# A change to a kernel

A Trainium2 kernel in Tile. Each change is traced through the code before it is run; then its result is given, and at the end why.

## The inputs

From the reference program:

~~~python
D_MODEL = 1024
BATCH = 1
SEQ = 256
DEPTH = 2
HEAD_DIM = 64
ROPE_THETA = 10000.0
NORM_EPS = 1e-6
N_BRANCH = 4
BRANCH_W = 4 * HEAD_DIM
A_HEADS = 4
A_BLOCK = 256
A_TOPK = 3
B_HEADS = 4
B_CMP_LEN = 32
B_CMP_STRIDE = 16
B_CMP_HIDDEN = 256
B_SLC_LEN = 64
B_SLC_TOPN = 16
B_WINDOW = 512
C_HEADS = 4
D_HEADS = 4
D_PATTERNS = ((128, 1), (512, 4), (2048, 16))
GATHER_QBLOCK = 32
DENSE_QBLOCK = 128
IN_SIZES = (
    BRANCH_W, BRANCH_W, BRANCH_W, BRANCH_W,
    BRANCH_W, 6 * HEAD_DIM, BRANCH_W, 3 * B_HEADS,
    3 * BRANCH_W, BRANCH_W,
    3 * len(D_PATTERNS) * D_HEADS * HEAD_DIM, BRANCH_W,
    N_BRANCH * D_MODEL,
)
IN_WIDTH = sum(IN_SIZES)
kernel_name = 'hybrid_moba_nsa_stickbreak_dilated'
_drawn_inputs = setup_inputs
def setup_inputs(seed: int = 0) -> dict:
    key = jax.random.key(seed)
    ks = jax.random.split(key, 9)
    f32 = jnp.float32
    x = jax.random.normal(ks[0], (BATCH, SEQ, D_MODEL), f32)
    norm_w = 1.0 + 0.02 * jax.random.normal(ks[1], (DEPTH, D_MODEL), f32)
    w_in = jax.random.normal(ks[2], (DEPTH, D_MODEL, IN_WIDTH), f32) * D_MODEL ** -0.5
    nsa_cmp_pos = 0.02 * jax.random.normal(ks[3], (DEPTH, 2, B_CMP_LEN, HEAD_DIM), f32)
    nsa_cmp_w1 = jax.random.normal(ks[4], (DEPTH, 2, B_CMP_LEN * HEAD_DIM, B_CMP_HIDDEN), f32) * (B_CMP_LEN * HEAD_DIM) ** -0.5
    nsa_cmp_w2 = jax.random.normal(ks[5], (DEPTH, 2, B_CMP_HIDDEN, HEAD_DIM), f32) * B_CMP_HIDDEN ** -0.5
    w_up = jax.random.normal(ks[6], (DEPTH, N_BRANCH, BRANCH_W, D_MODEL), f32) * BRANCH_W ** -0.5
    w_out = jax.random.normal(ks[7], (DEPTH, D_MODEL, D_MODEL), f32) * D_MODEL ** -0.5
    final_norm_w = 1.0 + 0.02 * jax.random.normal(ks[8], (D_MODEL,), f32)
    return {'x': x, 'norm_w': norm_w, 'w_in': w_in, 'nsa_cmp_pos': nsa_cmp_pos,
            'nsa_cmp_w1': nsa_cmp_w1, 'nsa_cmp_w2': nsa_cmp_w2, 'w_up': w_up,
            'w_out': w_out, 'final_norm_w': final_norm_w}
def setup_inputs(seed=0):
    import zlib
    import numpy as np
    out = dict(_drawn_inputs(seed))
    spreads = {}
    factors = {'norm_w': 4.807, 'nsa_cmp_pos': 8.0, 'final_norm_w': 2.994}
    for name, (base, spread) in spreads.items():
        noise = np.random.default_rng([zlib.crc32(name.encode()), seed]).standard_normal(out[name].shape)
        drawn = base * np.exp(spread * noise) if base else spread * noise
        out[name] = __import__('jax').numpy.asarray(drawn.astype(out[name].dtype))
    for name, factor in factors.items():
        out[name] = (out[name] * factor).astype(out[name].dtype)
    return out
~~~

## The kernel

This version passes the check below. Parts that the changes do not touch are left out, as marked.

~~~python
from contextlib import ExitStack
import concourse.bass as bass
import concourse.tile as tile
from concourse import mybir
from concourse._compat import with_exitstack
F32 = mybir.dt.float32
F32R = mybir.dt.float32r
AF = mybir.ActivationFunctionType
ALU = mybir.AluOpType
S = 256
D = 1024
L = 2
HD = 64
KT = D // 128
NEG = -1e30
RAW_BUFS = 4
W_BUFS = 6
WMAX = 1072
N_QKV = 16
N_P1 = 6
# ... lines 21 to 35 stand in the diff
            it.append(("U", (i, c), 1))
    it += [("N", "o0", 2), ("N", "o1", 2), ("N2", ("o2", "o3"), 4)]
    return it
def chunk_cols():
    c = {"bq": COL["qb"], "aq": COL["qa"], "ak": COL["ka"], "av": COL["va"], "ga": COL["ga"],
         "gb": COL["gb"], "gc": COL["gc"], "gd": COL["gd"],
         "cq": COL["qc"], "ck": COL["kc"], "cv": COL["vc"]}
    for g in range(3):
# ... lines 44 to 53 stand in the diff
    vec = nc.vector
    act = nc.scalar.activation
    def sb(name, shape, dt=F32):
        return pool.tile(shape, dt, name=name)
    class Ring:
        def __init__(self, name, n, shape, dt=F32, p=pool):
            self.free = [p.tile(shape, dt, name=f"{name}{i}") for i in range(n)]
        def get(self):
            return self.free.pop(0)
        def put(self, t):
            self.free.append(t)
    iden = sb("iden", [128, 128])
    cosT = sb("cosT", [128, 2, 64])
    sinT = sb("sinT", [128, 2, 64])
    masks = sb("masks", [128, 5, 384])
    cmask = sb("cmask", [128, 2, 2, 16])
    pe = sb("pe", [128, L, 32])
    w2k = sb("w2k", [128, L, 2, 128])
    w2v = sb("w2v", [128, L, 2, 64])
    mhalf = sb("mhalf", [128, 1])
    zero = sb("zero", [128, 1])
    xt = sb("xt", [128, 2, D])
    hh = [sb(f"hh{i}", [128, KT, S], F32R) for i in range(2)]
    hl = [sb(f"hl{i}", [128, KT, S], F32R) for i in range(2)]
    wid = [sb(f"wid{i}", [128, 2, S]) for i in range(4)]
    widh = sb("widh", [128, 2, S], F32R)
    widl = sb("widl", [128, 2, S], F32R)
    ss = sb("ss", [128, 2, 5])
    rstd = sb("rstd", [128, 2])
    ms = sb("ms", [128, 2])
    hc = sb("hc", [64, 256])
    pc = sb("pc", [128, 2, 4, 32])
# ... lines 86 to 93 stand in the diff
    wl = Ring("wl", W_BUFS, [128, WMAX], F32R)
    qkv = Ring("qkv", N_QKV, [128, 512])
# ... lines 96 to 102 stand in the diff
    psS = Ring("psS", 2, [128, 512], F32, psum)
    psT = Ring("psT", 2, [128, 512], F32, psum)
    psO = psum.tile([128, 2, S], F32, name="psO")
    done = set()
    def rot(ring):
        t = ring.get()
        ring.put(t)
        return t
    items = []
    for l in range(L):
        for kind, name, n in layer_items():
            items.append((l, kind, name, n))
    halves = []
    half_src = {}
    n_reg = 0
    for l, kind, name, n in items:
        for j in range(n):
            if kind == "K":
                src, size = w_kvb[l, j], WMAX
            elif kind == "U":
                src, size = w_up[l, name[0], name[1]], 512
            else:
# ... lines 125 to 189 stand in the diff
        vec.tensor_reduce(out=ms[:, tt:tt + 1], in_=ss[:, tt, :], op=ALU.add, axis=mybir.AxisListType.X)
        nc.gpsimd.tensor_tensor(out=rstd[:, tt:tt + 1], in0=ms[:, tt:tt + 1], in1=mhalf, op=ALU.pow)
    def norm_scaled(tt, j, nw):
        t = qkv.get()
        vec.scalar_tensor_tensor(out=t, in0=xt[:, tt, 512 * j:512 * j + 512], scalar=rstd[:, tt:tt + 1],
                                 in1=nw[:, 512 * j:512 * j + 512], op0=ALU.mult, op1=ALU.mult)
        return t
    def norm_T(tt, j, t, l):
        b = rot(psT)
        for k in range(4):
            nc.tensor.transpose(b[:, 128 * k:128 * k + 128], t[:, 128 * k:128 * k + 128], iden)
        qkv.put(t)
        bv = b.rearrange("p (k t) -> p k t", k=4)
        o = slice(4 * j, 4 * j + 4), slice(128 * tt, 128 * tt + 128)
        nc.scalar.copy(hh[0][:, o[0], o[1]], bv)
        vec.tensor_tensor(out=hl[0][:, o[0], o[1]], in0=bv, in1=hh[0][:, o[0], o[1]].bitcast(F32),
                          op=ALU.subtract)
    def norm_a(tt, nw):
        norm_rstd(tt)
        return [norm_scaled(tt, j, nw) for j in range(2)]
    def norm_b(tt, ts, l):
        for j in range(2):
# ... lines 212 to 218 stand in the diff
            hi = his[h0 + k // 4][:, (k % 4) * w:(k % 4 + 1) * w]
            lo = los[h0 + k // 4][:, (k % 4) * w:(k % 4 + 1) * w]
            a, b = lhi[:, k, 128 * tt:128 * tt + 128], llo[:, k, 128 * tt:128 * tt + 128]
# ... lines 222 to 233 stand in the diff
        T = len(tts)
        t0 = tts[0]
        vec.tensor_tensor(out=t1[:, :n].rearrange("p (t h d) -> p t h d", t=T, h=nh),
                          in0=src.rearrange("p (t h d) -> p t h d", t=T, h=nh),
                          in1=cosT[:, t0:t0 + T, :].unsqueeze(2).to_broadcast([128, T, nh, 64]), op=ALU.mult)
        for i, tt in enumerate(tts):
            m = nh * 64
            vec.tensor_tensor(
                out=t2[:, i * m:(i + 1) * m].rearrange("p (h u d) -> p h u d", h=nh, u=2),
                in0=src[:, i * m:(i + 1) * m].rearrange("p (h u d) -> p h u d", h=nh, u=2)[:, :, ::-1, :],
# ... lines 244 to 249 stand in the diff
            for tt in range(2):
                nc.tensor.transpose(b[:, 256 * p + 128 * tt:256 * p + 128 * tt + 128],
                                    t[:, 256 * tt + 128 * p:256 * tt + 128 * p + 128], iden)
        copy_to(eng, dst, b)
    T_ = {}
    def post_rope(l, name, bank):
        t1, t2 = ropes(bank, 4, (0, 1))
        r = None
        if name == "bq":
            r = qkv.get()
            nc.scalar.copy(r, bank)
# ... lines 261 to 278 stand in the diff
        nc.scalar.copy(q, bank)
# ... lines 280 to 285 stand in the diff
        t = rope.get()
        act(out=t, in_=bank, func=AF.Tanh, scale=0.5)
        vec.scalar_tensor_tensor(out=wid[i].rearrange("p a b -> p (a b)"), in0=t, scalar=1.0, in1=bank,
                                 op0=ALU.add, op1=ALU.mult)
# ... lines 290 to 295 stand in the diff
        ts = []
        k = qkv.get()
        kt = qkv.get()
        kv = kt.rearrange("p (t s u d) -> p t s u d", t=2, s=2, u=2)
        for tt in range(2):
# ... lines 301 to 303 left out
            vec.tensor_tensor(
# ... lines 305 to 307 left out
                op=ALU.add)
            rope.put(t1)
# ... lines 310 to 316 stand in the diff
                nc.tensor.transpose(b[:, 256 * s + 128 * tt:256 * s + 128 * tt + 128],
                                    kt[:, 256 * tt + 128 * s:256 * tt + 128 * s + 128], iden)
        nc.scalar.copy(k, b)
# ... lines 320 to 326 stand in the diff
        bv = bank[:, 0:256].rearrange("p (b m u) -> p u m b", m=8, u=2)
        for br in range(2):
# ... lines 329 to 337 left out
        for br in range(2):
            xv = xk[:, 240 * br:240 * br + 240].rearrange("p (m b) -> p m b", b=15)
            c = 64 * br
            nc.scalar.copy(Xs[:, :, c:c + 15], xv)
            vec.tensor_tensor(out=Xs[:, :, c + 32:c + 47], in0=xv, in1=Xs[:, :, c:c + 15].bitcast(F32),
# ... lines 343 to 348 stand in the diff
        r, c = 32 * br, 64 * br
# ... lines 350 to 357 stand in the diff
        t_, u_ = t[0:64, 0:256], u[0:64, 0:256]
        nc.scalar.activation(out=t_, in_=hc, func=AF.Square)
        vec.tensor_scalar(out=t_, in0=t_, scalar1=0.044715, scalar2=1.0, op0=ALU.mult, op1=ALU.add)
        vec.tensor_tensor(out=t_, in0=t_, in1=hc, op=ALU.mult)
# ... lines 362 to 368 stand in the diff
        p1.put(u)
# ... lines 370 to 404 stand in the diff
        vec.reciprocal(out=m2[:, 0:8], in_=m1[:, 0:8])
        m2v = m2[:, 0:8].rearrange("p (a h) -> p a h", a=2)
        vec.tensor_tensor(out=m2v, in0=m2v, in1=sg[:, :, 0:4], op=ALU.mult)
        vec.tensor_tensor(out=pc[:, :, :, 0:16], in0=tv, in1=m2v.unsqueeze(3).to_broadcast([128, 2, 4, 16]), op=ALU.mult)
# ... lines 409 to 421 stand in the diff
        mm(b[:, 128:384], q[r:r + 64, qo + 128:qo + 256], k[r:r + 64, ko:ko + 256], start=True, stop=True)
        return b
    def score(b, p, g, mk, acc, first):
        for i, (c0, c1) in enumerate(((0, 128), (128, 384))):
# ... lines 426 to 430 left out
        pv = p[:, 0:384 * G].rearrange("p (g c) -> p g c", g=G)
        o = 2 * (G - 1)
        for i, (c0, c1) in enumerate(((0, 128), (128, 384))):
            act(out=pv[:, :, c0:c1], in_=pv[:, :, c0:c1], func=AF.Exp, bias=acc[:, o + i:o + i + 1], scale=-1.0,
                accum_out=acc[:, 8 + i:9 + i])
        vec.reciprocal(out=acc[:, 10:12], in_=den)
        if gate is not None:
            vec.tensor_tensor(out=acc[:, 10:12], in0=acc[:, 10:12], in1=gate, op=ALU.mult)
        for i, (c0, c1) in enumerate(((0, 128), (128, 384))):
# ... lines 440 to 453 left out
    def close_branch(l, i, scale):
        vec.scalar_tensor_tensor(out=wid[i].rearrange("p a b -> p (a b)"), in0=psO.rearrange("p a b -> p (a b)"),
                                 scalar=scale, in1=wid[i].rearrange("p a b -> p (a b)"), op0=ALU.mult, op1=ALU.mult)
        done.add((l, "wid", i))
    def vslice(v, tt, o):
# ... lines 459 to 477 stand in the diff
        b = mm_S(q, k, o, o, r)
# ... lines 479 to 489 stand in the diff
        if h == 3:
            qkv.put(q), qkv.put(k), qkv.put(v)
        yield from finish_head(l, 0, h, 1.0, NEXT[0])
    def head_b(l, h):
        q, k, v = T_[l, "bq"], T_[l, "bk"], T_[l, "bv"]
        r, o = 64 * (h % 2), 256 * (h // 2)
        ps, accs = [], []
        for s in range(2):
            b = mm_S(q, k, o, 256 * s, r)
            p, acc = p1.get(), small.get()
            score(b, p, 0, 0, acc, True)
# ... lines 501 to 519 stand in the diff
        if h == 3:
            qkv.put(q), qkv.put(k), qkv.put(v)
        yield from finish_head(l, 1, h, 1.0, NEXT[1])
    def head_c(l, h):
        q, k, v = T_[l, "cq"], T_[l, "ck"], T_[l, "cv"]
        r, o = 64 * (h % 2), 256 * (h // 2)
        b = mm_S(q, k, o, o, r)
        t, m, c = p1.get(), p1.get(), p1.get()
        vec.tensor_tensor(out=t[:, 0:384], in0=b[:, 0:384], in1=masks[:, 4, :], op=ALU.add)
        act(out=t[:, 0:384], in_=t[:, 0:384], func=AF.Tanh, scale=0.0625)
        vec.tensor_scalar(out=m[:, 0:384], in0=t[:, 0:384], scalar1=-0.5, scalar2=0.5, op0=ALU.mult, op1=ALU.add)
        nc.gpsimd.memset(c[:, 128:129], 1.0)
        nc.gpsimd.memset(c[:, 386:387], 1.0)
        for d0, n, c0 in ((0, 128, 0), (128, 256, 130)):
            vec.tensor_tensor_scan(out=c[:, c0:c0 + n][:, ::-1], data0=m[:, d0:d0 + n][:, ::-1],
                                   data1=zero.to_broadcast([128, n]), initial=1.0, op0=ALU.mult, op1=ALU.add)
        for d0, n, c0 in ((0, 128, 0), (128, 256, 130)):
# ... lines 537 to 546 stand in the diff
        if h == 3:
            qkv.put(q), qkv.put(k), qkv.put(v)
        yield from finish_head(l, 2, h, 0.5, NEXT[2])
    def head_d(l, h):
        r, o = 64 * (h % 2), 256 * (h // 2)
        p, acc = pd.get(), small.get()
        for g in range(3):
# ... lines 554 to 568 stand in the diff
            mm_PV(h, vslice(v, 0, 64 * h), vslice(v, 1, 64 * h), pts[g], g == 0, g == 2)
            ptr.put(pts[g])
        if h == 3:
            for g in range(3):
# ... lines 573 to 579 stand in the diff
    yacc = {}
    def post_merge(l, i, c, bank):
        t = tm.get()
# ... lines 583 to 591 stand in the diff
        for m in range(2):
            o = bank[:, 256 * m:256 * m + 256]
            for k in range(2):
                a, b = hi[:, k, 128 * m:128 * m + 128], lo[:, k, 128 * m:128 * m + 128]
# ... lines 596 to 607 stand in the diff
            y = yacc[c]
            vec.scalar_tensor_tensor(out=tf, in0=tf, scalar=1.0, in1=bank, op0=ALU.add, op1=ALU.mult)
# ... lines 610 to 616 left out
    def post_out(l, c, tt, bank):
        xs = xt[:, tt, 256 * c:256 * c + 256]
# ... lines 619 to 649 stand in the diff
                for j in range(2):
                    bank = pp.get()
# ... lines 652 to 683 left out
        elif kind == "W1":
# ... lines 685 to 688 left out
            def work():
                Xs = hh[1].rearrange("p a b -> p (a b)").rearrange("p (m c) -> p m c", c=128)
                for k in range(4):
# ... lines 692 to 697 stand in the diff
            bank = pp.get()
# ... lines 699 to 701 left out
        elif kind == "U":
            i, c = name
# ... lines 704 to 709 stand in the diff
        post_out(l, c, tt, bank)
        if c == 3:
# ... lines 712 to 787 stand in the diff
def _pack(inputs):
    import numpy as np
    w_in = np.asarray(inputs["w_in"])
    w1 = np.asarray(inputs["nsa_cmp_w1"])
# ... lines 792 to 803 left out
        for kind, name, n in layer_items():
# ... lines 805 to 831 left out
    pos = np.arange(S, dtype=f)
# ... lines 833 to 848 left out
    w2k = np.concatenate([w2[0], w2[0]], axis=-1)
    nw = np.concatenate([np.asarray(inputs["norm_w"]), np.asarray(inputs["final_norm_w"])[None]], axis=0)
# ... lines 851 to 857 left out
def kernel(**inputs):
# ... lines 859 to 866 left out
    for name in _INS:
        a = _np.ascontiguousarray(packed[name])
        arrays[f"{name}_dram"] = a
        args.append(nc.dram_tensor(f"{name}_dram", a.shape, _mybir.dt.from_np(a.dtype), kind="ExternalInput").ap())
    args.append(nc.dram_tensor("out_0_dram", (S, D), _mybir.dt.float32, kind="ExternalOutput").ap())
# ... lines 872 to 875 left out
~~~

## The check

Each version is built for the chip and then run in the instruction-level simulator with its race detector on. The run must end, and the outputs must be finite and agree with the reference within bounds. A version can fail by a data race, a semaphore race, a deadlock, NaN or inf, wrong values, a read of memory that it has not written, or a refusal by the build. The simulator fills memory that was never written with NaN and refuses most reads of bytes that still belong to an earlier tile. Tile gives a tile its slot at its first write; tiles of one tag take their slots in the order in which the code first writes them, while other ready work may be reordered; a deadlock over slots is found when the kernel is built.

## Change 1, to the kernel above

~~~diff
--- before.py
+++ after.py
@@ -21,15 +21,17 @@
 COL = dict(qa=0, ka=256, va=512, ga=768, qb=1024, kvb=1280, gb=1664, nsa=1920,
            qc=1932, kc=2188, vc=2444, gc=2700, qd=2956, kd=3724, vd=4492, gd=5260, merge=5516)
 def layer_items():
+    w1 = [("W1", (b, j), 1) for b in range(2) for j in range(4)]
+    ds = [("N", f"d{n}{g}", 2) for g in range(3) for n in "qkv"]
+    ts = [("T", "cq", 2), ("T", "ck", 2), ("N", "cv", 2), ("T", "gb", 2), ("T", "gc", 2), ("T", "gd", 2)]
     it = [("N2", ("bq", "aq"), 4), ("N", "ak", 2), ("N", "av", 2), ("T", "ga", 2), ("K", "bkv", 2),
           ("T1", "kcvc", 1)]
-    w1 = [("W1", (b, j), 1) for b in range(2) for j in range(4)]
-    ds = [("N", f"d{n}{g}", 2) for g in range(3) for n in "qkv"]
     for j in range(9):
-        it.append(ds[j])
+        if j < 6:
+            it.append(ts[j])
         if j < 8:
             it.append(w1[j])
-    it += [("T", "gb", 2), ("T", "cq", 2), ("T", "ck", 2), ("N", "cv", 2), ("T", "gc", 2), ("T", "gd", 2)]
+        it.append(ds[j])
     for i in range(4):
         for c in range(4):
             it.append(("M", (i, c), 2))
@@ -44,10 +46,124 @@
         for n in "qkv":
             c[f"d{n}{g}"] = COL[n + "d"] + 256 * g
     return c
+class Clock:
+    def __init__(self):
+        self.t = dict(pe=0.0, act=0.0, dve=0.0, pool=0.0, dma=0.0)
+        self.wr, self.rd = {}, {}
+    @staticmethod
+    def span(ap):
+        shape = ap.tensor.shape
+        row = 1
+        for n in shape[1:]:
+            row *= n
+        dims = ap.ap
+        p0 = ap.offset // row
+        lo = hi = ap.offset % row
+        for st, n in dims[1:]:
+            if st >= 0:
+                hi += st * (n - 1)
+            else:
+                lo += st * (n - 1)
+        return ap.tensor.name, (p0, p0 + dims[0][1], lo, hi + 1)
+    @staticmethod
+    def latest(book, key, sp):
+        m = 0.0
+        for (a, b, c, d), t in book.get(key, {}).items():
+            if t > m and a < sp[1] and sp[0] < b and c < sp[3] and sp[2] < d:
+                m = t
+        return m
+    def ready(self, *aps):
+        return max(self.latest(self.wr, *self.span(a)) for a in aps) + LAT
+    def idle(self, *aps):
+        r = 0.0
+        for a in aps:
+            s = self.span(a)
+            r = max(r, self.latest(self.wr, *s), self.latest(self.rd, *s))
+        return r + LAT
+    def note(self, eng, outs, ins, dur):
+        start = self.t[eng]
+        si = [self.span(a) for a in ins]
+        so = [self.span(a) for a in outs]
+        for s in si:
+            start = max(start, self.latest(self.wr, *s) + (0.0 if eng == "pe" else LAT))
+        if eng != "pe":
+            for s in so:
+                start = max(start, self.latest(self.wr, *s), self.latest(self.rd, *s) + LAT)
+        else:
+            for s in so:
+                start = max(start, self.latest(self.rd, *s) + LAT)
+        end = start + dur
+        if eng != "dma":
+            self.t[eng] = end
+        for book, spans in ((self.rd, si), (self.wr, so)):
+            for k, s in spans:
+                book.setdefault(k, {})[s] = end
+        return end
+LAT = 0.2
+WARM = 3
+END = object()
+MAXA = 4
+BACKLOG = 0.8
+LEAD = 2
+HORIZON = 0.3
+URGENT = 2.5
+def _is_ap(x):
+    return isinstance(x, bass.AP)
+class Engine:
+    OUT = ("out", "accum_out")
+    IN = ("in_", "in0", "in1", "data0", "data1", "lhsT", "rhs", "scalar", "scalar1", "scalar2", "bias", "scale",
+          "identity")
+    def __init__(self, eng, key, clk):
+        self.eng, self.key, self.clk = eng, key, clk
+    def __getattr__(self, op):
+        f = getattr(self.eng, op)
+        def call(*a, **k):
+            outs = [a[0]] if a else []
+            ins = [x for x in a[1:] if _is_ap(x)]
+            outs += [k[n] for n in self.OUT if _is_ap(k.get(n))]
+            ins += [k[n] for n in self.IN if _is_ap(k.get(n))]
+            self.clk.note(self.key, outs, ins, self.cost(op, outs, ins, k))
+            return f(*a, **k)
+        return call
+    def cost(self, op, outs, ins, k):
+        n = 1
+        for d in outs[0].shape[1:]:
+            n *= d
+        if self.key == "pe":
+            if op == "transpose":
+                return 0.11
+            m = 1
+            for d in ins[1].shape[1:]:
+                m *= d
+            if ins[1].dtype == F32R:
+                return max(m, 256) * 0.000426
+            return max(0.21, m * 0.00169)
+        if self.key == "act":
+            p = sum(_is_ap(k.get(x)) for x in ("bias", "scale", "accum_out"))
+            return 0.00083 * n + 0.1 + 0.09 * p
+        if self.key == "dve":
+            if op == "tensor_reduce":
+                n = ins[0].shape[1] * (ins[0].shape[2] if len(ins[0].shape) > 2 else 1)
+            if op == "reciprocal":
+                return 0.006 * n + 0.07
+            return (0.00052 if op in ("tensor_scalar", "memset") else 0.00104) * n + 0.065
+        if self.key == "pool":
+            return 0.5 if op == "tensor_tensor" else 0.001 * n + 0.04
+        return 0.0
+class Timed:
+    def __init__(self, nc, clk):
+        self.tensor = Engine(nc.tensor, "pe", clk)
+        self.vector = Engine(nc.vector, "dve", clk)
+        self.scalar = Engine(nc.scalar, "act", clk)
+        self.gpsimd = Engine(nc.gpsimd, "pool", clk)
 @with_exitstack
 def kernel_body(ctx: ExitStack, tc: tile.TileContext, x_in, w_half, w_kvb, w_up, norm_w, pe_in,
                       w2k_in, w2v_in, rope_in, mask_in, cmask_in, iden_in, out):
-    nc = tc.nc
+    dma = tc.nc.sync.dma_start
+    dma2 = tc.nc.sync.dma_start
+    clk = Clock()
+    nc = Timed(tc.nc, clk)
+    clk.t["pe"] = clk.t["dma"] = 0.0
     pool = ctx.enter_context(tc.tile_pool(name="sb", bufs=1))
     psum = ctx.enter_context(tc.tile_pool(name="ps", bufs=1, space=bass.MemoryType.PSUM))
     mm = nc.tensor.matmul
@@ -86,8 +202,9 @@
     sg = sb("sg", [128, 2, 12])
     gtk = sb("gtk", [128, 2, 16])
     gtv = sb("gtv", [128, 2, 4, 32])
-    kct = sb("kct", [128, 16])
-    vct = sb("vct", [128, 64])
+    kct = sb("kct", [128, 2, 16])
+    junk = sb("junk", [128, 1])
+    vct = sb("vct", [128, 4, 64])
     pct = sb("pct", [128, S])
     raw = Ring("raw", RAW_BUFS, [128, WMAX])
     wh = Ring("wh", W_BUFS, [128, WMAX], F32R)
@@ -96,7 +213,7 @@
     rope = Ring("rope", 3, [128, 512])
     p1 = Ring("p1", N_P1, [128, 388])
     pd = Ring("pd", 2, [128, 3 * 384])
-    ptr = Ring("ptr", 4, [128, 384])
+    ptr = Ring("ptr", 6, [128, 384])
     tm = Ring("tm", 2, [128, 2, S])
     small = Ring("small", 10, [128, 16])
     pp = Ring("pp", 3, [128, 512], F32, psum)
@@ -125,65 +242,121 @@
                 src, size = w_half[n_reg], 1024
                 n_reg += 1
             halves.append((src, size))
-    state = dict(load=0, split=0, freed=0)
+    pos = []
+    p_ = 0.0
+    for l, kind, name, n in items:
+        d = {"U": 1.3, "W1": 0.9}.get(kind, 2.6)
+        for j in range(n):
+            pos.append(p_)
+            if not (kind in ("N", "N2", "K") and j % 2 == 0):
+                p_ += d if kind not in ("N", "N2", "K") else 2 * d
+    state = dict(at=0, pos=0.0, load=0, hi=0, lo=0)
     raws = {}
     his = {}
     los = {}
-    def emit_loads():
-        while state["load"] < len(halves) and raw.free:
+    def emit_loads(upto=1 << 30):
+        while state["load"] < min(len(halves), upto) and raw.free:
             h = state["load"]
             src, size = halves[h]
             t = raw.get()
-            nc.sync.dma_start(out=t[:, :size], in_=src)
+            dma(out=t[:, :size], in_=src)
+            clk.t["dma"] = max(clk.t["dma"], clk.idle(t) + 0.5) + size * 0.00143
+            clk.wr.setdefault(t.name, {})[(0, 128, 0, WMAX)] = clk.t["dma"] + 1.8
             raws[h] = t
             state["load"] += 1
-    def emit_split():
-        h = state["split"]
-        src, size = halves[h]
+    def emit_hi():
+        h = state["hi"]
+        size = halves[h][1]
+        his[h], los[h] = wh.get(), wl.get()
+        nc.scalar.copy(his[h][:, :size], raws[h][:, :size])
+        state["hi"] += 1
+    def emit_lo():
+        h = state["lo"]
+        size = halves[h][1]
         t = raws.pop(h)
-        a, b = wh.get(), wl.get()
-        nc.scalar.copy(a[:, :size], t[:, :size])
-        vec.tensor_tensor(out=b[:, :size], in0=t[:, :size], in1=a[:, :size].bitcast(F32), op=ALU.subtract)
+        vec.tensor_tensor(out=los[h][:, :size], in0=t[:, :size], in1=his[h][:, :size].bitcast(F32), op=ALU.subtract)
         raw.put(t)
-        his[h], los[h] = a, b
-        state["split"] += 1
+        state["lo"] += 1
         emit_loads()
+    def need_splits(n):
+        while state["lo"] < n:
+            if state["hi"] == state["lo"]:
+                emit_hi()
+            emit_lo()
+    def run_splits(horizon):
+        go = True
+        while go:
+            go = False
+            t = clk.t["pe"]
+            h = state["hi"]
+            if wh.free and h in raws:
+                u = t + pos[h] - state["pos"] - URGENT
+                if u < clk.t["act"] or max(clk.t["act"], clk.ready(raws[h])) < t + horizon:
+                    emit_hi()
+                    go = True
+            h = state["lo"]
+            if h < state["hi"]:
+                u = t + pos[h] - state["pos"] - URGENT
+                if clk.t["dve"] < t + horizon or u < clk.t["dve"]:
+                    emit_lo()
+                    go = True
     def release(h):
         wh.put(his.pop(h))
         wl.put(los.pop(h))
     posts = []
     attn_q = []
     attn = []
-    MAXA = 2
-    def step_fillers():
-        for g in list(posts):
-            if next(g, "end") == "end":
-                posts.remove(g)
-        for g in list(attn):
-            if next(g, "end") == "end":
-                attn.remove(g)
-        while len(attn) < MAXA and attn_q and attn_q[0][0] <= done:
-            g = attn_q.pop(0)[1]
-            attn.append(g)
-            if next(g, "end") == "end":
-                attn.remove(g)
-            break
+    def advance(c):
+        r = next(c[0], END)
+        c[1] = r
+        return r is not END
+    def due(c):
+        t = c[1]() if c[1] else 0.0
+        return None if t is None else t
+    def fill(slack, limit):
+        n = 0
+        for lst in (posts, attn):
+            for c in list(lst):
+                while n < limit:
+                    t = due(c)
+                    if t is None or t > clk.t["pe"] + slack:
+                        break
+                    n += 1
+                    if not advance(c):
+                        lst.remove(c)
+                        break
+        if n < limit and len(attn) < MAXA and attn_q and attn_q[0][0] <= done:
+            lead = state["lo"] - state["at"]
+            t0 = max(clk.idle(psS.free[0]), attn_q[0][2]())
+            if (max(clk.t["act"], clk.t["dve"]) < clk.t["pe"] + BACKLOG and lead >= LEAD and pd.free and len(p1.free) >= 3 and t0 < clk.t["pe"] + slack):
+                c = [attn_q.pop(0)[1], None]
+                n += 1
+                if advance(c):
+                    attn.append(c)
+        return n
+    def force():
+        if not fill(1e9, 1) and attn_q and attn_q[0][0] <= done and len(attn) < MAXA:
+            c = [attn_q.pop(0)[1], None]
+            if advance(c):
+                attn.append(c)
     def drain(need):
         n = 0
         while not need <= done:
-            step_fillers()
+            force()
             n += 1
             assert n < 10000, (need - done, [a[0] - done for a in attn_q[:1]], len(attn), len(posts))
-    def wait(k):
-        for _ in range(k):
-            yield
     def copy_to(eng, out_, in_):
-        if eng == "a":
+        if clk.t["act"] <= clk.t["dve"]:
             nc.scalar.copy(out_, in_)
         else:
             vec.tensor_copy(out_, in_)
-    def square(tt, c0, c1, col):
-        j = rot(p1)
+    def square(tt, c0, c1, col, eng="a"):
+        j = rot(rope)
+        if eng == "v":
+            xs = xt[:, tt, c0:c1]
+            vec.scalar_tensor_tensor(out=j[:, :c1 - c0], in0=xs, scalar=1.0 / 1024.0, in1=xs, op0=ALU.mult,
+                                     op1=ALU.mult, accum_out=ss[:, tt, col:col + 1])
+            return
         act(out=j[:, :c1 - c0], in_=xt[:, tt, c0:c1], func=AF.Square, scale=1.0 / 32.0,
             accum_out=ss[:, tt, col:col + 1])
     def norm_rstd(tt):
@@ -212,7 +385,7 @@
             norm_T(tt, j, ts[j], l)
     def load_nw(l):
         t = pd.get()
-        nc.sync.dma_start(out=t[:, :D], in_=norm_w[l:l + 1, :].broadcast_to([128, D]))
+        dma2(out=t[:, :D], in_=norm_w[l:l + 1, :].broadcast_to([128, D]))
         return t
     def mm_N(o, tt, h0, w, lhi, llo):
         for k in range(KT):
@@ -222,12 +395,16 @@
             mm(o, a, hi, start=(k == 0), stop=False)
             mm(o, a, lo, start=False, stop=False)
             mm(o, b, hi, start=False, stop=(k == KT - 1))
+            if k % 2:
+                yield
     def mm_T(o, h):
         for k in range(KT):
             hi, lo = his[h][:, 128 * k:128 * k + 128], los[h][:, 128 * k:128 * k + 128]
             mm(o, hi, hh[0][:, k, :], start=(k == 0), stop=False)
             mm(o, hi, hl[0][:, k, :], start=False, stop=False)
             mm(o, lo, hh[0][:, k, :], start=False, stop=(k == KT - 1))
+            if k % 2:
+                yield
     def ropes(src, nh, tts):
         n = len(tts) * nh * 64
         t1, t2 = rope.get(), rope.get()
@@ -244,6 +421,19 @@
                 in1=sinT[:, tt, :].rearrange("p (u d) -> p u d", u=2).unsqueeze(1).to_broadcast([128, nh, 2, 32]),
                 op=ALU.mult)
         return t1, t2
+    def bank_free(ring):
+        return clk.idle(ring.free[0])
+    def when(*aps, ring=None):
+        return lambda: max(clk.ready(*aps), bank_free(ring) if ring else 0.0)
+    seq = {}
+    def my_turn(key, n, *aps):
+        def f():
+            if seq["order"][seq["next"]] != key or len(ptr.free) < n:
+                return None
+            return max(clk.ready(*aps), bank_free(psT))
+        return f
+    def cond(key):
+        return lambda: 0.0 if key in done else None
     def transposes4(dst, t, eng):
         b = rot(psT)
         for p in range(2):
@@ -261,18 +451,19 @@
         vec.tensor_tensor(out=t1, in0=t1, in1=t2, op=ALU.add)
         rope.put(t2)
         pp.put(bank)
-        yield from wait(3)
+        yield when(t1, ring=psT)
         q = qkv.get()
         transposes4(q, t1, "a")
         T_[l, name] = q
         rope.put(t1)
         if r is not None:
-            yield
+            yield when(r, ring=psT)
             q = qkv.get()
             transposes4(q, r, "a")
             qkv.put(r)
             T_[l, "bqr"] = q
         done.add((l, name))
+        return
         yield
     def post_copy(l, name, bank):
         q = qkv.get()
@@ -280,6 +471,7 @@
         pp.put(bank)
         T_[l, name] = q
         done.add((l, name))
+        return
         yield
     def post_gate(l, name, bank):
         i = "abcd".index(name[1])
@@ -290,6 +482,7 @@
         rope.put(t)
         pp.put(bank)
         done.add((l, name))
+        return
         yield
     def post_bkv(l, banks):
         v = qkv.get()
@@ -310,7 +503,7 @@
             rope.put(t2)
             pp.put(banks[tt])
         vec.tensor_scalar(out=sg, in0=sg, scalar1=0.5, scalar2=0.5, op0=ALU.mult, op1=ALU.add)
-        yield from wait(3)
+        yield when(kt, ring=psT)
         b = rot(psT)
         for s in range(2):
             for tt in range(2):
@@ -320,7 +513,6 @@
         qkv.put(kt)
         T_[l, "bk"], T_[l, "bv"] = k, v
         done.add((l, "bkv"))
-        yield
     def post_kcvc(l, bank):
         Xs = hh[1].rearrange("p a b -> p (a b)").rearrange("p (m c) -> p m c", c=128)
         xk = rope.get()
@@ -343,6 +535,7 @@
                               op=ALU.subtract)
         rope.put(xk)
         done.add((l, "kcvc"))
+        return
         yield
     def post_hidden(l, br, bank):
         t = rot(p1)
@@ -350,8 +543,8 @@
         nc.scalar.copy(t[r:r + 15, 0:256], bank[c + 32:c + 47, 0:256])
         vec.tensor_tensor(out=hc[r:r + 15, :], in0=bank[c:c + 15, 0:256], in1=t[r:r + 15, 0:256], op=ALU.add)
         pp.put(bank)
-        yield
         if br == 1:
+            yield lambda: clk.ready(hc)
             yield from cmp_branch(l)
     def cmp_branch(l):
         t, u = p1.get(), p1.get()
@@ -362,7 +555,7 @@
         act(out=t_, in_=t_, func=AF.Tanh, scale=0.7978845608028654)
         vec.scalar_tensor_tensor(out=u_, in0=t_, scalar=1.0, in1=hc, op0=ALU.add, op1=ALU.mult)
         p1.put(t)
-        yield from wait(2)
+        yield when(u, ring=psT)
         b = rot(psT)
         for k in range(2):
             nc.tensor.transpose(b[:, 64 * k:64 * k + 64], u[0:64, 128 * k:128 * k + 128], iden[0:64, 0:64])
@@ -370,35 +563,37 @@
         bv = b[:, 0:128].rearrange("p (k c) -> p k c", k=2)
         act(out=gtk, in_=bv[:, :, 0:16], func=AF.Copy, scale=0.5)
         act(out=gtv, in_=bv[:, :, 32:64].unsqueeze(2).to_broadcast([128, 2, 4, 32]), func=AF.Copy, scale=0.5)
-        yield from wait(1)
+        yield when(gtk, gtv, ring=psT)
         b = rot(psT)
         for k in range(2):
             mm(b[:, 0:16], w2k[:, l, k, :], gtk[:, k, :], start=(k == 0), stop=(k == 1))
         for k in range(2):
             mm(b[:, 64:128], gtv[:, k].rearrange("p a b -> p (a b)"), w2v[:, l, k, :], start=(k == 0), stop=(k == 1))
-        nc.scalar.copy(kct, b[:, 0:16])
-        nc.scalar.copy(vct, b[:, 64:128])
-        yield from wait(1)
+        nc.scalar.copy(kct[0:64, 0, :], b[0:64, 0:16])
+        vec.tensor_copy(kct[64:128, 1, :], b[64:128, 0:16])
+        for h in range(4):
+            copy_to(None, vct[32 * h:32 * h + 32, h, :], b[32 * h:32 * h + 32, 64:128])
+        while (l, "bq") not in done:
+            yield cond((l, "bq"))
+        yield when(kct, vct, T_[l, "bqr"], ring=psS)
         q = T_[l, "bqr"]
-        bs = [rot(psS), rot(psS)]
-        for e in range(2):
-            r = 64 * e
-            for tt in range(2):
-                for p in range(2):
-                    mm(bs[e][:, 32 * tt + 16 * p:32 * tt + 16 * p + 16],
-                       q[r:r + 64, 256 * p + 128 * tt:256 * p + 128 * tt + 128], kct[r:r + 64, :], start=True, stop=True)
+        b = rot(psS)
+        for tt in range(2):
+            for p in range(2):
+                mm(b[:, 64 * tt + 32 * p:64 * tt + 32 * p + 32], q[:, 256 * p + 128 * tt:256 * p + 128 * tt + 128],
+                   kct.rearrange("p a n -> p (a n)"), start=True, stop=True)
         t = p1.get()
         tv = t[:, 0:128].rearrange("p (a h n) -> p a h n", a=2, h=4)
         t8 = t[:, 0:128].rearrange("p (g n) -> p g n", n=16)
         m1, m2 = small.get(), small.get()
-        for e in range(2):
-            vec.tensor_tensor(out=tv[:, :, e::2, :], in0=bs[e][:, 0:64].rearrange("p (a h n) -> p a h n", a=2, h=2),
-                              in1=cmask[:, 0].unsqueeze(2).to_broadcast([128, 2, 2, 16]), op=ALU.add)
+        vec.tensor_tensor(out=tv, in0=b[:, 0:128].rearrange("p (a h n) -> p a h n", a=2, h=4),
+                          in1=cmask[:, 0].unsqueeze(2).to_broadcast([128, 2, 4, 16]), op=ALU.add)
         vec.tensor_reduce(out=m1[:, 0:8], in_=t8, op=ALU.max, axis=mybir.AxisListType.X)
         vec.tensor_tensor(out=t8, in0=t8, in1=m1[:, 0:8].unsqueeze(2).to_broadcast([128, 8, 16]), op=ALU.subtract)
         act(out=t[:, 0:128], in_=t[:, 0:128], func=AF.Exp, scale=0.125)
         qkv.put(q)
-        yield
+        while (l, "bkv") not in done:
+            yield cond((l, "bkv"))
         vec.tensor_tensor(out=tv, in0=tv, in1=cmask[:, 1].unsqueeze(2).to_broadcast([128, 2, 4, 16]), op=ALU.mult)
         vec.tensor_reduce(out=m1[:, 0:8], in_=t8, op=ALU.add, axis=mybir.AxisListType.X)
         vec.tensor_scalar(out=m1[:, 0:8], in0=m1[:, 0:8], scalar1=1e-30, scalar2=None, op0=ALU.max)
@@ -409,13 +604,12 @@
         p1.put(t)
         small.put(m1)
         small.put(m2)
-        yield from wait(1)
+        yield when(pc, ring=psT)
         b = rot(psT)
         for tt in range(2):
             nc.tensor.transpose(b[:, 128 * tt:128 * tt + 128], pc[:, tt].rearrange("p h n -> p (h n)"), iden)
         nc.scalar.copy(pct, b[:, 0:256])
         done.add((l, "cmp"))
-        yield
     def mm_S(q, k, qo, ko, r):
         b = rot(psS)
         mm(b[:, 0:128], q[r:r + 64, qo:qo + 128], k[r:r + 64, ko:ko + 128], start=True, stop=True)
@@ -459,19 +653,19 @@
         return v[:, 256 * tt + o:256 * tt + o + 64]
     def turn(l, i, h):
         while (l, "pv", i, h) not in done:
-            yield
+            yield cond((l, "pv", i, h))
     def finish_head(l, i, h, scale, last):
         done.add((l, "pv", i, h + 1))
         if h == 3:
+            done.add((l, "pvs", i))
             gn = (l, "g" + "abcd"[i])
             while gn not in done:
-                yield
-            yield
+                yield cond(gn)
+            yield when(psO)
             close_branch(l, i, scale)
             if last is not None:
                 done.add((l, "pv", last, 0))
-        yield
-    NEXT = {0: 1, 1: 3, 3: 2, 2: None}
+    NEXT = {0: 1, 1: 2, 2: 3, 3: None}
     def head_a(l, h):
         q, k, v = T_[l, "aq"], T_[l, "ak"], T_[l, "av"]
         r, o = 64 * (h % 2), 256 * (h // 2)
@@ -479,11 +673,12 @@
         p, acc = p1.get(), small.get()
         score(b, p, 0, 0, acc, True)
         softmax(p, 1, acc)
-        yield from wait(2)
+        yield my_turn((l, 0, h), 1, p)
         pt = transpose_P(p, 0)
+        seq["next"] += 1
         p1.put(p)
         small.put(acc)
-        yield from wait(1)
+        yield when(pt)
         yield from turn(l, 0, h)
         mm_PV(h, vslice(v, 0, 64 * h), vslice(v, 1, 64 * h), pt, True, True)
         ptr.put(pt)
@@ -501,19 +696,20 @@
             softmax(p, 1, acc, gate=sg[:, :, 4 * (s + 1) + h])
             ps.append(p)
             accs.append(acc)
-            yield
-        yield
+            if s == 0:
+                yield lambda: bank_free(psS)
         pts = []
         for s in range(2):
+            yield my_turn((l, 1, h), 2 - s, ps[s])
             pts.append(transpose_P(ps[s], 0))
             p1.put(ps[s])
             small.put(accs[s])
-            yield
+        seq["next"] += 1
+        yield when(*pts)
         while (l, "cmp") not in done:
-            yield
+            yield cond((l, "cmp"))
         yield from turn(l, 1, h)
-        mm(psO[r:r + 64, h // 2, :], vct[32 * h:32 * h + 32, :], pct[32 * h:32 * h + 32, :], start=True, stop=False,
-           tile_position=(32 * h, r))
+        mm(psO[r:r + 64, h // 2, :], vct[:, h, :], pct, start=True, stop=False)
         for s in range(2):
             mm_PV(h, v[:, 64 * s:64 * s + 64], v[:, 128 + 64 * s:128 + 64 * s + 64], pts[s], False, s == 1)
             ptr.put(pts[s])
@@ -537,10 +733,11 @@
             vec.scalar_tensor_tensor(out=t[:, d0:d0 + n], in0=t[:, d0:d0 + n], scalar=1.0, in1=c[:, c0 + 1:c0 + 1 + n],
                                      op0=ALU.add, op1=ALU.mult)
         p1.put(m), p1.put(c)
-        yield from wait(2)
+        yield my_turn((l, 2, h), 1, t)
         pt = transpose_P(t, 0)
+        seq["next"] += 1
         p1.put(t)
-        yield from wait(1)
+        yield when(pt)
         yield from turn(l, 2, h)
         mm_PV(h, vslice(v, 0, 64 * h), vslice(v, 1, 64 * h), pt, True, True)
         ptr.put(pt)
@@ -554,15 +751,16 @@
             b = mm_S(T_[l, f"dq{g}"], T_[l, f"dk{g}"], o, o, r)
             score(b, p, g, 1 + g, acc, g == 0)
             if g < 2:
-                yield
+                yield lambda: bank_free(psS)
         softmax(p, 3, acc)
-        yield from wait(2)
         pts = []
         for g in range(3):
+            yield my_turn((l, 3, h), 3 - g, p)
             pts.append(transpose_P(p, 384 * g))
-            yield
+        seq["next"] += 1
         pd.put(p)
         small.put(acc)
+        yield when(*pts)
         yield from turn(l, 3, h)
         for g in range(3):
             v = T_[l, f"dv{g}"]
@@ -573,7 +771,9 @@
                 for n in "qkv":
                     qkv.put(T_[l, f"d{n}{g}"])
         yield from finish_head(l, 3, h, 1.0, NEXT[3])
-    def split_wid(i):
+    wsplit = [None]
+    def split_wid(l, i):
+        wsplit[0] = (l, i)
         nc.scalar.copy(widh, wid[i])
         vec.tensor_tensor(out=widl, in0=wid[i], in1=widh.bitcast(F32), op=ALU.subtract)
     Tm = {}
@@ -583,9 +783,9 @@
         act(out=t.rearrange("p a b -> p (a b)"), in_=bank, func=AF.Tanh, scale=0.5)
         pp.put(bank)
         Tm[l, i, c] = t
-        if c == 0:
+        if c == 0 and wsplit[0] != (l, i):
             drain({(l, "wid", i)})
-            split_wid(i)
+            split_wid(l, i)
     def mm_U(bank, h):
         hi = his[h][:, 0:512].rearrange("p (k c) -> p k c", k=2)
         lo = los[h][:, 0:512].rearrange("p (k c) -> p k c", k=2)
@@ -596,12 +796,15 @@
                 mm(o, a, widh[:, k, :], start=(k == 0), stop=False)
                 mm(o, a, widl[:, k, :], start=False, stop=False)
                 mm(o, b, widh[:, k, :], start=False, stop=(k == 1))
+            yield
     def post_U(l, i, c, bank):
         t = Tm.pop((l, i, c))
         tf = t.rearrange("p a b -> p (a b)")
         yl = hl[1][:, 2 * c:2 * c + 2, :].rearrange("p a b -> p (a b)")
         yh = hh[1][:, 2 * c:2 * c + 2, :].rearrange("p a b -> p (a b)")
         if i == 0:
+            while not qkv.free:
+                force()
             y = yacc[c] = qkv.get()
             vec.scalar_tensor_tensor(out=y, in0=tf, scalar=1.0, in1=bank, op0=ALU.add, op1=ALU.mult)
         else:
@@ -619,31 +822,44 @@
         vec.scalar_tensor_tensor(out=xs, in0=bank[:, 0:256], scalar=0.25, in1=xs, op0=ALU.mult, op1=ALU.add)
         pp.put(bank)
         square(tt, 256 * c, 256 * c + 256, c)
-    def final(tt, nw):
+        if l == L - 1:
+            if c == 0:
+                fin[tt] = [qkv.get(), qkv.get()]
+            vec.tensor_tensor(out=fin[tt][c // 2][:, 256 * (c % 2):256 * (c % 2) + 256], in0=xs,
+                              in1=nws[L][:, 256 * c:256 * c + 256], op=ALU.mult)
+    fin = {}
+    def final(tt):
         norm_rstd(tt)
         for j in range(2):
-            t = norm_scaled(tt, j, nw)
-            nc.sync.dma_start(out=out[128 * tt:128 * tt + 128, 512 * j:512 * j + 512], in_=t)
-            qkv.put(t)
+            t = fin[tt][j]
+            if j:
+                act(out=t, in_=t, func=AF.Copy, scale=rstd[:, tt:tt + 1])
+            else:
+                vec.tensor_scalar(out=t, in0=t, scalar1=rstd[:, tt:tt + 1], scalar2=None, op0=ALU.mult)
+            dma(out=out[128 * tt:128 * tt + 128, 512 * j:512 * j + 512], in_=t)
     def queue_attention(l):
         done.add((l, "pv", 0, 0))
+        seq["order"] = [(l, i, h) for i in (0, 1, 2, 3) for h in range(4)] + [None]
+        seq["next"] = 0
         n = lambda *a: {(l, x) for x in a}
         for h in range(4):
-            attn_q.append((n("aq", "ak", "av"), head_a(l, h)))
+            attn_q.append((n("aq", "ak", "av"), head_a(l, h), lambda: clk.ready(T_[l, "aq"], T_[l, "ak"])))
         for h in range(4):
-            attn_q.append((n("bq", "bkv"), head_b(l, h)))
+            attn_q.append((n("bq", "bkv"), head_b(l, h), lambda: clk.ready(T_[l, "bq"], T_[l, "bk"])))
         for h in range(4):
-            attn_q.append((n(*[f"d{a}{g}" for a in "qkv" for g in range(3)]), head_d(l, h)))
+            attn_q.append((n("cq", "ck", "cv"), head_c(l, h), lambda: clk.ready(T_[l, "cq"], T_[l, "ck"])))
         for h in range(4):
-            attn_q.append((n("cq", "ck", "cv"), head_c(l, h)))
+            attn_q.append((n(*[f"d{a}{g}" for a in "qkv" for g in range(3)]), head_d(l, h),
+                           lambda: clk.ready(T_[l, "dq0"], T_[l, "dk0"])))
     POST = {"aq": post_rope, "ak": post_rope, "bq": post_rope, "av": post_copy, "cq": post_copy, "ck": post_copy,
             "cv": post_copy, "ga": post_gate, "gb": post_gate, "gc": post_gate, "gd": post_gate}
     for g in range(3):
         POST[f"dq{g}"] = POST[f"dk{g}"] = post_rope
         POST[f"dv{g}"] = post_copy
     def add_post(g):
-        if next(g, "end") != "end":
-            posts.append(g)
+        c = [g, None]
+        if advance(c):
+            posts.append(c)
     def slots_of(l, kind, name, h0):
         if kind == "N2" and name[0] == "o2":
             for tt in range(2):
@@ -692,6 +908,7 @@
                     m = 4 * j + k
                     mm(bank[:, 0:256], Xs[:, m, :], his[h0][:, 256 * k:256 * k + 256], start=(m == 0), stop=False)
                     mm(bank[:, 0:256], Xs[:, m, :], los[h0][:, 256 * k:256 * k + 256], start=False, stop=(m == 15))
+                yield
             yield (work, (lambda: add_post(post_hidden(l, br, bank))) if j == 3 else None, [h0])
         elif kind == "M":
             i, c = name
@@ -704,6 +921,7 @@
             bank = pp.get()
             yield (lambda: mm_U(bank, h0), lambda: post_U(l, i, c, bank), [h0])
     hid = [None]
+    wfree = [None]
     nws = {}
     pend = {}
     def out_done(l, c, tt, bank):
@@ -712,76 +930,110 @@
             if l + 1 < L:
                 pend[tt] = norm_a(tt, nws[l + 1])
             else:
-                final(tt, nws[l + 1])
-                if tt == 1:
-                    pd.put(nws[l + 1])
+                final(tt)
     def first_done(l, j):
         pass
     with tc.manual_schedule():
-        nc.sync.dma_start(out=xt[:, 0, :], in_=x_in[0:128, :])
-        nws[0] = load_nw(0)
-        nc.sync.dma_start(out=xt[:, 1, :], in_=x_in[128:256, :])
-        nc.gpsimd.dma_start(out=iden, in_=iden_in)
-        nc.gpsimd.dma_start(out=cosT, in_=rope_in[:, 0])
-        nc.gpsimd.dma_start(out=sinT, in_=rope_in[:, 1])
-        nc.gpsimd.dma_start(out=masks, in_=mask_in)
-        nc.gpsimd.dma_start(out=cmask, in_=cmask_in)
-        nc.gpsimd.dma_start(out=pe, in_=pe_in)
-        nc.gpsimd.dma_start(out=w2k, in_=w2k_in)
-        nc.gpsimd.dma_start(out=w2v, in_=w2v_in)
+        vec.memset(ss, 0.0)
+        vec.memset(ss[:, :, 4:5], 1e-6)
         vec.memset(mhalf, -0.5)
         vec.memset(zero, 0.0)
-        vec.memset(ss, 0.0)
-        vec.memset(ss[:, :, 4:5], 1e-6)
+        act(out=junk, in_=zero, func=AF.Square)
+        warm = rope.get()
+        vec.memset(warm, 0.0)
+        for j in range(2):
+            dma(out=xt[:, 0, 512 * j:512 * j + 512], in_=x_in[0:128, 512 * j:512 * j + 512])
+        dma2(out=iden, in_=iden_in)
+        nws[0] = load_nw(0)
+        emit_loads(2)
+        dma(out=xt[:, 1, :], in_=x_in[128:256, :])
+        emit_loads()
+        dma2(out=cosT, in_=rope_in[:, 0])
+        dma2(out=sinT, in_=rope_in[:, 1])
+        for _ in range(WARM):
+            mm(psS.free[0], warm[:, 0:128], warm, start=True, stop=True)
+        rope.put(warm)
+        clk.t["pe"] = clk.t["act"] = clk.t["dve"] = clk.t["pool"] = 3.1
+        clk.t["dma"] = 5.0
+        for tt in range(2):
+            square(tt, 0, 512, 0)
+            square(tt, 512, 1024, 1, "v")
+            pend[tt] = norm_a(tt, nws[0])
+            if tt == 0:
+                emit_hi()
+                norm_T(0, 0, pend[0][0], 0)
+                emit_lo()
+                norm_T(0, 1, pend[0][1], 0)
+                emit_hi()
+                emit_lo()
         nc.gpsimd.memset(hc, 0.0)
         nc.gpsimd.memset(pc, 0.0)
-        emit_loads()
-        for tt in range(2):
-            square(tt, 0, 384, 0)
-            square(tt, 384, 768, 1)
-            square(tt, 768, 1024, 2)
-            pend[tt] = norm_a(tt, nws[0])
-            if tt == 0:
-                norm_b(0, pend[0], 0)
-                emit_split(), emit_split()
-        slot_no = 0
-        slot_of_free = []
+        nc.gpsimd.memset(kct, 0.0)
+        nc.gpsimd.memset(vct, 0.0)
         h0 = 0
         for n, (l, kind, name, nh) in enumerate(items):
             if kind == "N2" and name[0] == "bq":
                 queue_attention(l)
+                wfree[0] = (l, 0)
                 pd.put(nws.pop(l)) if l else None
                 nc.gpsimd.memset(hh[1].bitcast(F32), 0.0)
             gen = slots_of(l, kind, name, h0)
             for si, (work, after, freed) in enumerate(gen):
-                boundary = kind == "N2"
                 if kind == "N2" and name[0] == "bq" and si == 1 and 1 in pend:
                     norm_b(1, pend.pop(1), l)
                     if l == 0:
                         pd.put(nws.pop(0))
                 if kind == "N2" and name[0] == "o2" and si == 3 and l + 1 < L:
                     norm_b(0, pend.pop(0), l + 1)
-                step_fillers()
-                need = h0 + nh
-                if kind == "T" or kind == "M":
-                    need = h0 + si + 1
+                if kind in ("T", "M"):
+                    lo_, hi_ = h0 + si, h0 + si + 1
                 elif kind == "N2":
-                    need = min(h0 + nh, h0 + 2 * (si % 2 + 1)) if si < 2 else h0 + nh
-                while state["split"] < need:
-                    emit_split()
+                    lo_, hi_ = h0 + 2 * (si % 2), h0 + 2 * (si % 2) + 2
+                else:
+                    lo_, hi_ = h0, h0 + nh
+                state["at"] = lo_
+                first = pos[lo_] + (2.6 if kind in ("N", "K") and si else 0.0)
                 if kind == "W1":
                     drain({(l, "kcvc")})
-                work()
-                cap = 2 if nh == 1 else 1
-                while cap and state["split"] < len(halves) and wh.free and state["split"] in raws:
-                    emit_split()
-                    cap -= 1
+                if kind == "U":
+                    ins = [widl]
+                elif kind == "W1":
+                    ins = [hh[1]]
+                elif kind in ("T", "M", "T1"):
+                    ins = [hl[0]]
+                else:
+                    tt = si // 2 if kind == "N2" else si
+                    ins = [hl[1 if name[0][0] == "o" else 0][:, :, 128 * tt:128 * tt + 128]]
+                run_splits(HORIZON)
+                g = None
+                while True:
+                    state["pos"] = first
+                    run_splits(HORIZON)
+                    fill(0.0, 2)
+                    run_splits(HORIZON)
+                    if g is None:
+                        need_splits(hi_)
+                        ins += [los[h] for h in range(lo_, hi_)]
+                        while max(clk.ready(*ins), 0.0) > clk.t["pe"] + 0.1 and fill(0.3, 1):
+                            run_splits(HORIZON)
+                        g = work()
+                    if next(g, END) is END:
+                        break
+                    first += 0.65
                 if after:
                     after()
                 for h in freed:
                     release(h)
-                if kind == "M" and name == (3, 0) and si == 0:
-                    nws[l + 1] = None
+                if kind == "U" and name[1] == 3:
+                    wfree[0] = (l, name[0] + 1)
+                if wfree[0] != wsplit[0] and (l, "wid", wfree[0][1]) in done and wfree[0][0] == l:
+                    split_wid(*wfree[0])
+            if n == 0:
+                dma2(out=masks, in_=mask_in)
+                dma2(out=cmask, in_=cmask_in)
+                dma2(out=pe, in_=pe_in)
+                dma2(out=w2k, in_=w2k_in)
+                dma2(out=w2v, in_=w2v_in)
             if kind == "M" and name == (3, 1):
                 nws[l + 1] = load_nw(l + 1)
             h0 += nh
~~~

### Trace

1. The hunks in order.
- `layer_items`: T items, W1 items and d items are interleaved; the order is cq, W1(0,0), dq0, ck, W1(0,1), dk0, cv, and so on.
- `Clock`, `Engine`, `Timed`: a Python timing model wraps every engine call; all DMAs move to the sync queue.
- `kct` becomes [128,2,16], `vct` [128,4,64], new `junk`; `ptr` grows from 4 to 6.
- `emit_split` becomes `emit_hi`/`emit_lo`; `fill`/`force` replace `step_fillers`; MAXA is 4; `copy_to` picks its engine by clock; `square` uses `rope` and gains a VectorE form with `accum_out`.
- `mm_N`, `mm_T`, `mm_U`, W1 `work` become generators; posts yield predicates.
- `cmp_branch`: PSUM bank `b` is evacuated by ScalarE and VectorE into `kct`, `vct`; one psS bank for scores.
- Heads: `my_turn` ordering; NEXT is 0,1,2,3; `head_b` uses a full 128-row matmul.
- `split_wid` may run early; `post_out` fills `fin`; `final` scales it.
- Prologue: warm-up matmuls, two `square` calls, memsets of `kct`, `vct`; late constant DMAs; new main loop.

2. Ordering of engines. The code has no explicit semaphores, and the kernel is written in Tile, which emits the waits from access history. What `tc.manual_schedule()` alters is not printed. The Python emission order therefore decides correctness.

3. PSUM bank shared by two engines in `cmp_branch`. ScalarE reads `b[0:64, 0:16]` (quadrants 0, 1), VectorE reads `b[64:128, 0:16]` (quadrants 2, 3). Then `copy_to` reads `b[32h:32h+32, 64:128]` on either engine, so VectorE may take h=0 in quadrant 0, which ScalarE has just read. The Trainium skill, page "PSUM — Partial Sum Buffer", says two readers on one bank and quadrant collide. All six reads go through the one tile `b`, and Tile serialises same-bank pairs of two engines within a tensor, which orders them.

4. Are `kct` and `vct` fully written? `nc.gpsimd.memset(kct, 0.0)` and `memset(vct, 0.0)` precede the item loop. Only `kct[0:64,0]`, `kct[64:128,1]` and `vct[32h:32h+32,h]` are rewritten, so the rest stays zero in both layers. Score columns: `64*tt + 32*p + 16*a + n`, read as `(a h n)` with h = 2p + a. Head h lives in rows `64*(h%2)`, columns `256*(h//2)`, so a = h%2 and p = h//2 agree. In `head_b`, `vct[:, h, :]` is zero outside rows 32h..32h+31, so the 128-row contraction with `pct` selects head h; `pct` is finite because `pc` was zeroed. Output `psO[r:r+64]` has 64 partitions, matching the 64 columns of `vct[:, h, :]`.

5. Four score groups in one bank, each `start=True, stop=True` on disjoint columns. A later start clears written-bits only, and nothing accumulates afterwards, so the data stands.

6. Warm-up. `mm(psS.free[0], warm[:, 0:128], warm, ...)` passes the tile itself; `warm` is memset first; output 128×512 fp32 is one bank. `Clock.span` uses `.tensor`, `.ap`, `.offset` on it and `clk.idle(t)` on raw tiles; the existing `vec.memset(mhalf, ...)` passes tiles as operands in the same way, and whether these attributes exist is builder behaviour outside the printed lines.

7. `square` on `rope`. During the prologue `rot(rope)` has three tiles after `rope.put(warm)`. First pass writes `ss` columns 0, 1 (x²/1024 each: (1/32)² and `scalar=1/1024`), columns 2, 3 are zero, column 4 is 1e-6. Sum is correct. In `post_out`, `rot(rope)` needs a free tile; rope posts are finished by then since attention needs them done.

8. SBUF total per partition, in bytes. Fixed tiles: iden 512, cos/sin 1024, masks 7680, cmask 256, pe 256, w2k 2048, w2v 1024, xt 8192, hh/hl 32768, wid 8192, widh/widl 4096, hc 1024, pc 1024, sg 96, gtk 128, gtv 1024, kct 128, vct 1024, pct 1024, small scalars about 200: 71,720. Rings: raw/wh/wl 16×4288 = 68,608; qkv 32,768; rope 6,144; p1 6×1552 = 9,312; pd 9,216; ptr 6×1536 = 9,216; tm 4,096; small 640: 140,000. Sum 211,720 against about 212,992 (208 KiB). With 32-byte rounding p1 becomes 1568 each (+96) and the scalars a little more, still about 1,100 bytes under. The margin is thin but positive; growth over the passing version is 3,072+768+64+32 = 3,936.

9. Does the `qkv` ring (16) underflow? Holdings early: bq, bqr, aq, ak, av, bk, bv, plus transient `kt`/`r`. Then cq, dq0, ck, dk0, cv, dv0 bring 13, then dq1, dk1, dv1, dq2, dk2, dv2 six more. Releases: aq/ak/av at head_a h=3, bqr in `cmp_branch` after W1(1,3) at j=7, b tiles after `cmp`. Without A released: 7+3+6 = 16 after dv1 (j=5), and dq2 would pop an empty list. With A released by j=6: 13, dq2 14, dk2 15 or 14 after bqr, dv2 15. Head A can start from the `ga` item and has more than fifteen items of `fill(0.0, 2)` calls; release by j=6 rests on `lead >= LEAD` and the backlog test, which the clock values decide. This is possible but not shown to fail.

10. `p1`, `pd`, `ptr`. Starts in `fill` require `pd.free` and `len(p1.free) >= 3`. `head_b` takes its second `p1` later; `post_hidden` does `rot(p1)` and `cmp_branch` takes two. Four B heads could hold up to 8 of 6, but in `fill` the fourth cannot start below 3 free: B0 two, B1 one leaves 3, B2 one leaves 2, and B1, B2 second gets take it to 0 unless B0 has transposed. `cmp_branch` arriving then would pop an empty list. B heads park on `cmp` holding `ptr` (2 each, 6 for B0..B2) while B3 waits at `my_turn` with two `p1`; four remain, covering `cmp_branch`. With MAXA full no C head starts. `load_nw` at M(3,1) needs `pd`: D heads take `pd`, and `post_merge` for (3,0) drains `wid` 3 first, so both are free.

11. Drain progress. `my_turn` order A, B, C, D matches queue order and NEXT. `head_d` needs 3 free `ptr`; earlier heads free theirs after `turn`, which depends only on earlier heads and gates gc, gd, emitted at j=4, 5. No cycle arises.

12. `split_wid` early. `wfree` moves to i+1 only after U(i,3) is emitted, so `widh` is overwritten after its last reader. `wid` key (l,4) is never in `done`. `ins = [hh[1]]` only feeds the clock.

13. `fin` and `final`. `nws[L]` is loaded at M(3,1) of the last layer, before the o items. `fin[tt]` is taken at c == 0; o0 precedes o1..o3 for both tt. Both halves are written before c == 3 calls `final`. Four `qkv` tiles plus four `yacc` fit in 16.

14. Late DMAs. masks, cmask, pe, w2k, w2v are emitted after item 0; the first reader, `score` in head A, needs ak and av (items 1, 2). `cosT`/`sinT` precede item 0.

15. Weighing. No certain fault appears. Possible ones: a Python ring underflow (steps 9, 10) or space (step 8), both build refusals. The riskiest new access is the two-engine read of bank `b`, closed by all reads sharing the tile from `b = rot(psT)`. A pass is the likelier outcome.

Verdict before the run: it passes the check (chance of passing: 62 in 100).

### Result

The version passed the check.

## Why change 1 passed

A near version failed with a data race:

~~~text
PsumBankConflict: PSUM bank conflict (core 0): PE WRITE(psO_162) and the earlier PE WRITE(psO_162) both use PSUM bank 7, partitions 0-31, and nothing orders them: the earlier instruction is PE instruction #1246 and engine PE is only synchronized with PE instructions through #1245. PSUM collision: two Tensor Engine matmuls from different row tiles (stationary operands at SBUF partitions 0 and 64, tiling mode 32x64) write the same PSUM bank quadrant (partitions 0-63 and 0-63) without ordering. The PE array runs different row tiles of one tiling mode concurrently; on trn2 this is NRT error 1004 (PSUM_COLLISION) at 4 or more fp32 columns per matmul and silently wrong sums at 1-2 columns.
[cut]
~~~

From that version to this one:

~~~diff
--- before.py
+++ after.py
@@ -205,5 +205,5 @@
     kct = sb("kct", [128, 2, 16])
     junk = sb("junk", [128, 1])
-    vct = sb("vct", [128, 64])
+    vct = sb("vct", [128, 4, 64])
     pct = sb("pct", [128, S])
     raw = Ring("raw", RAW_BUFS, [128, WMAX])
@@ -572,5 +572,6 @@
         nc.scalar.copy(kct[0:64, 0, :], b[0:64, 0:16])
         vec.tensor_copy(kct[64:128, 1, :], b[64:128, 0:16])
-        nc.scalar.copy(vct, b[:, 64:128])
+        for h in range(4):
+            copy_to(None, vct[32 * h:32 * h + 32, h, :], b[32 * h:32 * h + 32, 64:128])
         while (l, "bq") not in done:
             yield cond((l, "bq"))
@@ -709,6 +710,5 @@
             yield cond((l, "cmp"))
         yield from turn(l, 1, h)
-        mm(psO[r:r + 64, h // 2, :], vct[32 * h:32 * h + 32, :], pct[32 * h:32 * h + 32, :], start=True, stop=False,
-           tile_position=(32 * h, r))
+        mm(psO[r:r + 64, h // 2, :], vct[:, h, :], pct, start=True, stop=False)
         for s in range(2):
             mm_PV(h, v[:, 64 * s:64 * s + 64], v[:, 128 + 64 * s:128 + 64 * s + 64], pts[s], False, s == 1)
@@ -970,4 +970,5 @@
         nc.gpsimd.memset(pc, 0.0)
         nc.gpsimd.memset(kct, 0.0)
+        nc.gpsimd.memset(vct, 0.0)
         h0 = 0
         for n, (l, kind, name, nh) in enumerate(items):
~~~

The place that could most easily have broken is the compressed-branch matmul of `head_b` into `psO`. The near version used `vct[32 * h:32 * h + 32, :]` with `tile_position=(32 * h, r)`. Heads 0 and 2 both have `r = 0`, stationary operands at partitions 0 and 64, and outputs `psO[0:64, 0, :]` and `psO[0:64, 1, :]`. `psO` is 2×256×4 = 2048 bytes, one bank. That fits the message (32x64 mode, partitions 0 and 64), so heads 0 and 2 are likely the pair.

The rule comes from the message and from the Trainium skill, page "PSUM — Partial Sum Buffer": different row tiles of one tiling mode must not write one bank and quadrant at once, and disjoint columns do not help. The two agree.

The line `mm(psO[r:r + 64, h // 2, :], vct[:, h, :], pct, start=True, stop=False)` contracts over all 128 partitions from partition 0, so no 32-row tile remains. `nc.gpsimd.memset(vct, 0.0)` and the per-head copies keep rows outside 32h..32h+31 zero, so the sum selects head h.

The row-tiled line also stood in the kernel before change 1. With `MAXA = 2`, head 2 ran its `mm_S` and `transpose_P` work only after head 0 ended, which likely brought the ordering; with `MAXA = 4` heads parked on `cmp` can issue close together.

On a chip. No chip run of this version is shown, and a pass in the simulator leaves that open.

The trace in hindsight. By the code step 11 lists the waits wrongly: `finish_head` makes the first turns of B, C and D wait on ga, gb and gc, not gd, and `head_b` also waits on `cmp`; the pass bears out its finding that nothing deadlocks. Step 4 decided it: it showed `vct[:, h, :]` zero outside head h's rows, but only as a question of values. No step asked about row-tile writes into `psO`; step 15 named the two-engine read of `b`, examined in step 3, as riskiest instead. The SBUF sums recount to 140,000 for rings, 211,720 in all and 3,936 of growth. The pass settles the doubts on space (step 8), ring underflow (steps 9, 10) and tile attributes (step 6) for this build. Steps 2, 3 and 6 rested on unprinted builder behaviour, step 9 on clock values, step 13 on left-out slot order. No second fault was claimed.

To carry over. When a change brings row-tiled matmuls of one tiling mode (`tile_position` with different row starts) closer together on TensorE, check whether two of them write the same PSUM bank and quadrant, since queue order does not separate them and disjoint columns do not help. Where a full 128-row matmul over a zero-padded operand replaces them, find the line that writes the zeros.
